# A change to a kernel

A Trainium2 kernel in Tile. Each change is traced through the code before it is run; then its result is given, and at the end why.

## The inputs

From the reference program:

~~~python
D_MODEL = 1024
BATCH = 1
SEQ = 512
DEPTH = 1
CHUNK = 64
N_META = 16
HEAD_DIM = 64
D_RW = D_MODEL // 2
H_RW = D_RW // HEAD_DIM
D_FX = D_MODEL // 2
H_FX = D_FX // HEAD_DIM
LORA_W = 64
LORA_A = 64
LORA_G = 128
D_FF = 4 * D_MODEL
QBLK = 128
C_RW = 3 * D_RW + LORA_W + LORA_A + LORA_G
C_FX = 3 * D_FX + H_FX
C_GATE = 2 * D_MODEL
C_IN = C_RW + C_FX + C_GATE
NORM_EPS = 1e-6
GN_EPS = 64e-5
DECAY_OFFSET = 0.5
kernel_name = "rwkv7_fox_gated_hybrid_trunk"
_drawn_inputs = setup_inputs
def setup_inputs(seed: int = 0) -> dict:
    key = jax.random.key(seed)
    ks = jax.random.split(key, 26)
    nrm = lambda k, shape, s: jax.random.normal(k, shape, jnp.float32) * s
    L = DEPTH
    return {
        "x": nrm(ks[0], (BATCH, SEQ, D_MODEL), 1.0),
        "meta": nrm(ks[1], (N_META, D_MODEL), 1.0),
        "norm_mix": 1.0 + nrm(ks[2], (L, D_MODEL), 0.02),
        "w_in": nrm(ks[3], (L, D_MODEL, C_IN), D_MODEL ** -0.5),
        "b_gate": nrm(ks[4], (L, C_GATE), 0.1),
        "b_f": 1.0 + nrm(ks[5], (L, H_FX), 0.5),
        "tm_mu": jax.random.uniform(ks[6], (L, C_RW), jnp.float32),
        "w0": jax.random.uniform(ks[7], (L, D_RW), jnp.float32, -4.0, 1.0),
        "w_lora_up": nrm(ks[8], (L, LORA_W, D_RW), LORA_W ** -0.5),
        "a0": nrm(ks[9], (L, D_RW), 0.1),
        "a_lora_up": nrm(ks[10], (L, LORA_A, D_RW), LORA_A ** -0.5),
        "g_lora_up": nrm(ks[11], (L, LORA_G, D_RW), LORA_G ** -0.5),
        "k_k": 0.85 + nrm(ks[12], (L, D_RW), 0.05),
        "k_a": 1.0 + nrm(ks[13], (L, D_RW), 0.05),
        "r_k": nrm(ks[14], (L, H_RW, HEAD_DIM), 0.1),
        "lnx_g": 1.0 + nrm(ks[15], (L, D_RW), 0.02),
        "lnx_b": nrm(ks[16], (L, D_RW), 0.02),
        "q_gain": 1.0 + nrm(ks[17], (L, HEAD_DIM), 0.02),
        "k_gain": 1.0 + nrm(ks[18], (L, HEAD_DIM), 0.02),
        "w_out_rw": nrm(ks[19], (L, D_RW, D_MODEL), D_RW ** -0.5),
        "w_out_fx": nrm(ks[20], (L, D_FX, D_MODEL), D_FX ** -0.5),
        "w_o": nrm(ks[21], (L, D_MODEL, D_MODEL), D_MODEL ** -0.5),
        "norm_mlp": 1.0 + nrm(ks[22], (L, D_MODEL), 0.02),
        "w_up": nrm(ks[23], (L, D_MODEL, D_FF), D_MODEL ** -0.5),
        "w_down": nrm(ks[24], (L, D_FF, D_MODEL), D_FF ** -0.5),
    }
def setup_inputs(seed=0):
    import zlib
    import numpy as np
    out = dict(_drawn_inputs(seed))
    spreads = {}
    factors = {'norm_mix': 3.954,
     'b_gate': 3.612,
     'a0': 4.921,
     'k_k': 64.0,
     'k_a': 3.592,
     'lnx_g': 186.686,
     'lnx_b': 196.254,
     'q_gain': 38.164,
     'k_gain': 38.022,
     'norm_mlp': 12.945}
    for name, (base, spread) in spreads.items():
        noise = np.random.default_rng([zlib.crc32(name.encode()), seed]).standard_normal(out[name].shape)
        drawn = base * np.exp(spread * noise) if base else spread * noise
        out[name] = __import__('jax').numpy.asarray(drawn.astype(out[name].dtype))
    for name, factor in factors.items():
        out[name] = (out[name] * factor).astype(out[name].dtype)
    return out
~~~

## The kernel

This version passes the check below.

~~~python
import math
from contextlib import ExitStack
import concourse.bass as bass
import concourse.tile as tile
from concourse import mybir
from concourse._compat import with_exitstack
F32 = mybir.dt.float32
F32R = mybir.dt.float32r
BF16 = mybir.dt.bfloat16
I32 = mybir.dt.int32
AF = mybir.ActivationFunctionType
ALU = mybir.AluOpType
AX = mybir.AxisListType
PSUM = bass.MemoryType.PSUM
DRAM = bass.MemoryType.DRAM
T = 528
NM = 16
S = 512
TP = 576
PADT = TP - T
NCH = 9
NBG = 16
HOLD = ["inv0"]*8+["inv1"]*8
GB = 2
HT = T // 2
KB = 8
CDEC = math.exp(-0.5)
C_MU = 0
C_W0 = 14
C_A0 = 18
C_KK = 22
C_KA = 26
C_RK = 30
C_LG = 34
C_LB = 38
C_QG = 42
C_KG = 43
C_BG = 44
C_BF = 60
C_GN = 61
N_PAR = 69
B_LORA = 0
B_GD = 1
B_FL = 2
B_PAIR = 3
B_GATE = 3 + 24
def bc(ap, dim, n):
    shape = list(ap.shape)
    shape.insert(dim, n)
    return ap.unsqueeze(dim).to_broadcast(shape)
@with_exitstack
def kernel_body(ctx, tc, ht, x, win, par, cst, gain, lora, wout, wo, wup, wdn, out, dbg=None):
    nc = tc.nc
    dbg = dbg or {}
    mm = nc.tensor.matmul
    act = nc.scalar.activation
    V, G, A = nc.vector, nc.gpsimd, nc.scalar
    def dump(name, ap):
        if name in dbg:
            nc.sync.dma_start(dbg[name], ap)
    cp = ctx.enter_context(tc.tile_pool(name="cp", bufs=1))
    wp = ctx.enter_context(tc.tile_pool(name="wp", bufs=2))
    dr = ctx.enter_context(tc.tile_pool(name="dr", bufs=1, space=DRAM))
    xs = []
    cs = cp.tile([128, 4, 128], F32, name="cs")
    pr = cp.tile([128, N_PAR], F32, name="pr")
    ident, ones_blk, tmask, cmask = (cs[:, i, :] for i in range(4))
    pr1 = cp.tile([128, 14], F32, name="pr1")
    prh = cp.tile([128, 4, 4], F32, name="prh")
    qg8 = cp.tile([128, 1], F32, name="qg8")
    eps = cp.tile([128, 1], F32, name="eps")
    smask = cp.tile([128, NCH, 64], BF16, name="smask")
    def rsqrt(x, pool, tag, shape, iters=3):
        y = pool.tile(shape, F32, name=tag + "y", tag=tag + "y")
        w = pool.tile(shape, F32, name=tag + "w", tag=tag + "w")
        V.tensor_scalar(y.bitcast(I32), x.bitcast(I32), -0.5, float(0x5F3759DF), ALU.mult, ALU.add)
        c = 1.0
        for _ in range(iters):
            V.tensor_tensor(w, x, y, ALU.mult)
            V.tensor_tensor(w, w, y, ALU.mult)
            V.scalar_tensor_tensor(y, w, 3.0 * c * c, y, ALU.subtract, ALU.mult)
            c = -2.0 * c ** 3
        V.tensor_scalar(y, y, 1.0 / c, None, ALU.mult)
        return y
    def load_h(src, low, tag, bufs, behind=None):
        raw = wp.tile([128, 512], F32, name=tag + "raw", bufs=bufs[0])
        nc.sync.dma_start(raw, src)
        hi = wp.tile([128, 512], F32R, name=tag + "hi", bufs=bufs[1])
        lo = wp.tile([128, 512], F32R, name=tag + "lo", bufs=bufs[2])
        c = A.copy(hi, raw)
        if behind is not None:
            after(c, behind)
        low.tensor_tensor(lo, raw, hi.bitcast(F32), ALU.subtract)
        return hi, lo
    def load_w(src, low=V):
        return [load_h(src[:, 512 * j:512 * j + 512], low, "w", (3, 3, 3)) for j in range(2)]
    def wk(w, k):
        return [x[:, 128 * (k % 4):128 * (k % 4) + 128] for x in w[k // 4]]
    def after(ins, prev):
        tc.add_manual_dep(ins.ins, prev.ins.name, mybir.DependencyInfo(mybir.DependencyClass.NoSync, mybir.DependencyReason.DATA),
                          reason="one accumulation at a time")
    def pinned(prev):
        p = nc.scalar.preload_act_table_set("natural_log_exp_and_others")
        after(p, prev)
        return p
    def split(hi, lo, x):
        A.copy(hi, x)
        V.tensor_tensor(lo, x, hi.bitcast(F32), ALU.subtract)
    def passes(w, x):
        return ((w[0], x[0]), (w[0], x[1]), (w[1], x[0]))
    yp = ctx.enter_context(tc.tile_pool(name="yp", bufs=1))
    y_rw = yp.tile([128, 4, S], F32, name="y_rw")
    y_fx = yp.tile([128, 4, S], F32, name="y_fx")
    gates_d = [dr.tile([128, S], F32, name=f"gd{i}") for i in range(16)]
    with ExitStack() as st:
        up = st.enter_context(tc.tile_pool(name="up", bufs=1))
        ps = st.enter_context(tc.tile_pool(name="ps", bufs=2, space=PSUM))
        def ppj(name="ppj"):
            return ps.tile([128, 512], F32, name=name, tag="pj", bufs=2)
        def pat(name="pat"):
            return ps.tile([128, 512], F32, name=name, tag="at", bufs=2)
        def psm(name="psm"):
            return ps.tile([128, 512], F32, name=name, tag="sm", bufs=3)
        def pbg(name="pbg"):
            return ps.tile([128, 512], F32, name=name, tag="bg", bufs=1)
        uhi = up.tile([128, KB, T], F32R, name="uhi")
        ulo = up.tile([128, KB, T], F32R, name="ulo")
        U = (uhi, ulo)
        V.memset(eps, 1e-6)
        nc.scalar.preload_act_table_set("natural_log_exp_and_others")
        with tc.tile_pool(name="xp", bufs=2) as xp:
            ones = xp.tile([128, 128], F32, name="ones", bufs=1)
            V.memset(ones, 1.0)
            xt = xp.tile([128, 2, KB, HT], F32, name="xt", bufs=1)
            for t in range(2):
                for c in range(4):
                    nc.sync.dma_start(xt[:, t, 2 * c:2 * c + 2, :].rearrange("p a b -> p (a b)"), ht[t, c])
                if t == 0:
                    nc.sync.dma_start(pr, par)
                    w_first = load_w(win[B_FL], G)
            nc.sync.dma_start(cs.rearrange("p a b -> p (a b)"), cst)
            rss = []
            for t in range(2):
                pq = psm("pss")[:, :HT]
                for c in range(4):
                    sq = xp.tile([128, 2, HT], F32, name="sq", bufs=3)
                    act(sq, xt[:, t, 2 * c:2 * c + 2, :], AF.Square)
                    if c == 0:
                        acc = xp.tile([128, HT], F32, name="acc")
                        V.tensor_tensor(acc, sq[:, 0, :], sq[:, 1, :], ALU.add)
                    else:
                        for k in range(2):
                            V.tensor_tensor(acc, acc, sq[:, k, :], ALU.add)
                mm(pq, ones, acc, start=True, stop=True)
                rs = xp.tile([128, HT], F32, name="rs")
                act(rs, pq, AF.Ln, bias=eps, scale=1.0 / 1024)
                act(rs, rs, AF.Exp, scale=-0.5)
                rss.append(rs)
            for t in range(2):
                tk = slice(HT * t, HT * t + HT)
                for c in range(4):
                    for k in range(2 * c, 2 * c + 2):
                        V.scalar_tensor_tensor(xt[:, t, k, :], xt[:, t, k, :], pr[:, C_GN + k:C_GN + k + 1], rss[t], ALU.mult, ALU.mult)
                    kk = slice(2 * c, 2 * c + 2)
                    A.copy(uhi[:, kk, tk], xt[:, t, kk, :])
                    (V, G)[c % 2].tensor_tensor(ulo[:, kk, tk], xt[:, t, kk, :], uhi[:, kk, tk].bitcast(F32), ALU.subtract)
        V.tensor_scalar(pr1, pr[:, C_MU:C_MU + 14], -1.0, 1.0, ALU.mult, ALU.add)
        V.tensor_scalar(prh[:, 0, :], pr[:, C_W0:C_W0 + 4], 0.5, None, ALU.mult)
        V.tensor_scalar(prh[:, 1, :], pr[:, C_A0:C_A0 + 4], 0.5, None, ALU.mult)
        V.tensor_scalar(prh[:, 2, :], pr[:, C_KA:C_KA + 4], 0.5, None, ALU.mult)
        V.tensor_scalar(prh[:, 3, :], pr[:, C_KA:C_KA + 4], -0.5, 1.0, ALU.mult, ALU.add)
        V.tensor_scalar(qg8, pr[:, C_QG:C_QG + 1], 0.125, None, ALU.mult)
        G.memset(smask, 1.0)
        G.memset(smask[:, :, 0:1], 0.0)
        def proj(blk, evac, parts=((0, HT), (HT, T)), w=None):
            w = w or load_w(win[blk], G)
            for a0, a1 in parts:
                po = ppj("pj")[:, :a1 - a0]
                n = 0
                for k in range(KB):
                    for a, b in passes(wk(w, k), U):
                        mm(po, a, b[:, k, a0:a1], start=n == 0, stop=n == 23)
                        n += 1
                evac(po, slice(a0, a1))
        SEQ = ((NM, T),)
        rp = st.enter_context(tc.tile_pool(name="rp", bufs=1))
        def tshift(blk, dst):
            tm = rp.tile([128, 1 + T], F32, name="tm")
            V.memset(tm[:, 0:1], 0.0)
            def evac(po, sl):
                act(tm[:, sl.start + 1:sl.stop + 1], po, AF.Copy, scale=pr[:, C_MU + blk:C_MU + blk + 1])
                V.scalar_tensor_tensor(dst[:, sl], po, pr1[:, blk:blk + 1], tm[:, sl], ALU.mult, ALU.add)
            return evac
        fF = rp.tile([8, T], F32, name="fF", tag="lc")
        fF_d = dr.tile([8, T], F32, name="fF_d")
        f0 = rp.tile([8, T], F32, name="f0", tag="tha")
        f1 = rp.tile([8, T], F32, name="f1", tag="sq")
        proj(B_FL, lambda po, sl: act(f0[:, sl], po[:8], AF.Identity, bias=pr[:8, C_BF:C_BF + 1]), w=w_first)
        V.scalar_tensor_tensor(f1, f0, -1.0, f0, ALU.mult, ALU.max)
        act(f1, f1, AF.Exp, scale=-1.0)
        act(f1, f1, AF.Ln, bias=1.0)
        V.scalar_tensor_tensor(f1, f0, 0.0, f1, ALU.min, ALU.subtract)
        V.memset(f0, 1.0)
        V.tensor_tensor_scan(fF, f0, f1, 0.0, ALU.mult, ALU.add)
        nc.sync.dma_start(fF_d, fF)
        dump("F", fF)
        lhi = cp.tile([128, 2, T], F32R, name="lhi")
        llo = cp.tile([128, 2, T], F32R, name="llo")
        for blk in (B_LORA, B_GD):
            lf = rp.tile([128, TP], F32, name="lf", tag="okk")
            proj(blk, tshift(12 + blk, lf))
            if blk == B_LORA:
                act(lf[:64, :T], lf[:64, :T], AF.Tanh)
            else:
                act(lf[:, :T], lf[:, :T], AF.Tanh, scale=0.5)
                V.tensor_scalar(lf[:, :T], lf[:, :T], 0.5, 0.5, ALU.mult, ALU.add)
            split(lhi[:, blk, :], llo[:, blk, :], lf[:, :T])
        fp = st.enter_context(tc.tile_pool(name="fp", bufs=1))
        Tt = rp.tile([128, 2, NCH, 64], F32, name="Tt")
        G.memset(Tt, 0.0)
        def fox_features(p):
            def normed(blk, parts, gcol, name, aug, off):
                f = fp.tile([128, T], F32, name="ff", tag="ff")
                sq = fp.tile([128, T], F32, name="fsq", tag="fsq")
                def evac(po, sl):
                    s_ = act(sq[:, sl], po, AF.Square)
                    V.tensor_copy(f[:, sl], po)
                    pq = pat("pssq")[:, :sl.stop - sl.start]
                    mm(pq, ones_blk, sq[:, sl], start=True, stop=True)
                    pin = pinned(s_)
                    after(act(sq[:, sl], pq, AF.Ln, bias=eps, scale=1.0 / 64), pin)
                proj(blk, evac, parts)
                c0 = parts[0][0]
                act(sq[:, c0:], sq[:, c0:], AF.Exp, scale=-0.5)
                tiles = []
                for e in range(2):
                    hs = slice(64 * e, 64 * e + 64)
                    t = fp.tile([66, T - c0], F32, name=f"{name}{e}")
                    V.scalar_tensor_tensor(t[:64, :], f[hs, c0:], gcol[hs], sq[hs, c0:], ALU.mult, ALU.mult)
                    G.memset(t[64:66, :], off)
                    nc.sync.dma_start(t[aug:aug + 1, :], fF_d[2 * p + e:2 * p + e + 1, c0:])
                    tiles.append(t)
                return tiles
            b0 = B_PAIR + 6 * p
            q = normed(b0, SEQ, qg8, "qa", 64, -1.0)
            k = normed(b0 + 1, ((0, HT), (HT, T)), pr[:, C_KG:C_KG + 1], "ka", 65, 1.0)
            vf = fp.tile([128, T], F32, name="vf", tag="ff")
            proj(b0 + 2, lambda po, sl: A.copy(vf[:, sl], po))
            vt = fp.tile([128, 4, 128], F32, name="vt")
            vm = fp.tile([16, 128], F32, name="vm")
            pv = pat("pv")
            for j in range(4):
                nc.tensor.transpose(pv[:, 128 * j:128 * j + 128], vf[:, NM + 128 * j:NM + 128 * j + 128], ident)
            A.copy(vt.rearrange("p a b -> p (a b)"), pv)
            pvm = pat("pvm")
            nc.tensor.transpose(pvm[:16, :128], vf[:, :NM], ident)
            A.copy(vm, pvm[:16, :128])
            return q, k, vt, vm
        def attention(p, q, k, vt, vm):
            for i in range(4):
                n = NM + 128 * (i + 1)
                for e in range(2):
                    parts = [(0, n)] if n <= 512 else [(0, n - 256), (n - 256, n)]
                    scs, nms = [], []
                    for a, b in parts:
                        sc = pat("psc")[:, :b - a]
                        mm(sc, q[e][:, 128 * i:128 * i + 128], k[e][:, a:b], start=True, stop=True)
                        if b == n:
                            V.tensor_tensor(sc[:, b - a - 128:], sc[:, b - a - 128:], cmask, ALU.add)
                        nm = fp.tile([128, 1], F32, name="nm", bufs=4)
                        V.tensor_reduce(nm, sc, AX.X, ALU.max, negate=True)
                        scs.append(sc)
                        nms.append(nm)
                    if len(parts) == 2:
                        V.tensor_tensor(nms[0], nms[0], nms[1], ALU.min)
                    pe = fp.tile([128, T], F32, name="pe", bufs=2)
                    rsum = fp.tile([128, 2], F32, name="rsum", bufs=3)
                    for x, (a, b) in enumerate(parts):
                        act(pe[:, a:b], scs[x], AF.Exp, bias=nms[0], accum_out=rsum[:, x:x + 1])
                    if len(parts) == 2:
                        V.tensor_tensor(rsum[:, 0:1], rsum[:, 0:1], rsum[:, 1:2], ALU.add)
                    V.reciprocal(rsum[:, 0:1], rsum[:, 0:1])
                    V.tensor_scalar(pe[:, :n], pe[:, :n], rsum[:, 0:1], None, ALU.mult)
                    pt = pat("ppt")
                    ptm = pt[:16, 384:] if i < 3 else pat("ppm")[:16, :128]
                    nc.tensor.transpose(ptm, pe[:, :NM], ident)
                    for j in range(i + 1):
                        nc.tensor.transpose(pt[:, 128 * j:128 * j + 128], pe[:, NM + 128 * j:NM + 128 * j + 128], ident)
                    pT = fp.tile([128, 5, 128], F32, name="pT")
                    V.tensor_copy(pT[:, :i + 1, :].rearrange("p a b -> p (a b)"), pt[:, :128 * (i + 1)])
                    A.copy(pT[:16, 4, :], ptm)
                    hs = slice(64 * e, 64 * e + 64)
                    py = pat("py")
                    mm(py[hs, :128], vm[:, hs], pT[:16, 4, :], start=True, stop=False)
                    for j in range(i + 1):
                        mm(py[hs, :128], vt[:, j, hs], pT[:, j, :], start=False, stop=j == i)
                    A.copy(y_fx[hs, p, 128 * i:128 * i + 128], py[hs, :128])
        def v9(t):
            return t.rearrange("p (a b) -> p a b", b=64)
        def rw_prepare(g, pend):
            st_ = [Pair(2 * g + j, pend) for j in range(2)]
            for q in st_:
                q.decay()
                q.proj_k()
                q.proj_r()
                q.keys()
                q.proj_v()
                q.rows()
                q.scores()
            return [(q.L, q.Bm, q.bkT, q.ov, q.bv, q.lw) for q in st_]
        def pad(t):
            G.memset(t[:, :PADT], 0.0)
            return t[:, PADT:]
        class Pair:
            def __init__(self, p, pend):
                self.p, self.pend, self.b0 = p, pend, B_PAIR + 6 * p + 3
            def col(self, base):
                return pr[:, base + self.p:base + self.p + 1]
            def decay(self):
                p = self.p
                lw = [wp.tile([128, 2, 128], F32R, name=f"lw{i}", bufs=2) for i in range(2)]
                lraw = wp.tile([128, 512], F32, name="wraw", bufs=3)[:, :256]
                nc.sync.dma_start(lraw, lora[p])
                split(lw[0].rearrange("p a c -> p (a c)"), lw[1].rearrange("p a c -> p (a c)"), lraw)
                self.lw = lw
                def lora_up(rows, dst, bias):
                    for a0, a1 in ((0, HT), (HT, T)):
                        po = ppj("pup")[:, :HT]
                        for n, (a, b) in enumerate(passes([x[rows, 0, :] for x in lw], [x[rows, 0, a0:a1] for x in (lhi, llo)])):
                            mm(po, a, b, start=n == 0, stop=n == 2)
                        act(dst[:, a0:a1], po, AF.Tanh, bias=bias, scale=0.5)
                self.sg = sg = rp.tile([128, TP], F32, name="sg")
                sgr = pad(sg)
                lora_up(slice(0, 64), sgr, prh[:, 0, p:p + 1])
                self.tha = rp.tile([128, TP], F32, name="tha")
                lora_up(slice(64, 128), pad(self.tha), prh[:, 1, p:p + 1])
                V.tensor_scalar(sgr, sgr, 0.5, 0.5, ALU.mult, ALU.add)
                self.lc = lc = rp.tile([128, TP], F32, name="lc")
                V.tensor_tensor_scan(lc, smask.rearrange("p a b -> p (a b)"), sg, 0.0, ALU.mult, ALU.add)
                self.P = P = rp.tile([128, NCH, 64], F32, name="P")
                act(P.rearrange("p a b -> p (a b)"), lc, AF.Exp, scale=-CDEC)
                act(lc, lc, AF.Exp, scale=CDEC)
                V.tensor_copy(self.pend[:, p % 2, :], P[:, :, 63])
            def proj_k(self):
                self.okk = rp.tile([128, TP], F32, name="okk")
                proj(self.b0, tshift(3 * self.p, pad(self.okk)))
            def proj_r(self):
                self.orr = rp.tile([128, TP], F32, name="orr")
                proj(self.b0 + 1, tshift(3 * self.p + 1, pad(self.orr)))
            def proj_v(self):
                self.ov = rp.tile([128, TP], F32, name="ov", bufs=2)
                proj(self.b0 + 2, tshift(3 * self.p + 2, pad(self.ov)))
            def keys(self):
                p = self.p
                okr, thr, kp, pinv = self.okk[:, PADT:], self.tha[:, PADT:], self.sg, v9(self.lc)
                self.sq = sq = rp.tile([128, TP], F32, name="sq")
                s_ = act(sq[:, :T], okr, AF.Square, scale=self.col(C_KK))
                for hc in (slice(0, HT), slice(HT, T)):
                    pq = ppj("pkk")[:, :HT]
                    mm(pq, ones_blk, sq[:, hc], start=True, stop=True)
                    V.tensor_scalar(sq[:, hc], pq, 1e-24, None, ALU.max)
                pin = pinned(s_)
                after(act(sq[:, :T], sq[:, :T], AF.Ln), pin)
                act(sq[:, :T], sq[:, :T], AF.Exp, scale=-0.5)
                V.tensor_scalar(kp[:, PADT:], thr, prh[:, 2, p:p + 1], prh[:, 3, p:p + 1], ALU.mult, ALU.add)
                V.tensor_tensor(kp[:, PADT:], kp[:, PADT:], okr, ALU.mult)
                V.scalar_tensor_tensor(okr, okr, self.col(C_KK), sq[:, :T], ALU.mult, ALU.mult)
                kkn, kp3, tha3 = v9(self.okk), v9(kp), v9(self.tha)
                self.BK = BK = rp.tile([128, NCH, 3, 64], F32, name="BK", tag="BK")
                V.scalar_tensor_tensor(BK[:, :, 2, :], kkn, 0.5, pinv, ALU.mult, ALU.mult)
                V.scalar_tensor_tensor(BK[:, :, 0, :], tha3, 1.0, BK[:, :, 2, :], ALU.add, ALU.mult)
                A.copy(BK[:, :, 2, :], BK[:, :, 0, :])
                G.tensor_tensor(BK[:, :, 1, :], kp3, pinv, ALU.mult)
            def rows(self):
                kkn, r3, P, kp, sq = v9(self.okk), v9(self.orr), self.P, self.sg, self.sq
                self.L = []
                for e in range(2):
                    hs = slice(64 * e, 64 * e + 64)
                    l1 = rp.tile([128, NCH, 128], F32, name=f"L{e}", bufs=2)
                    V.scalar_tensor_tensor(l1[hs, :, 1:64], kkn[hs, :, 1:64], -1.0, P[hs, :, 0:63], ALU.mult, ALU.mult)
                    V.tensor_scalar(l1[hs, :, 0:1], kkn[hs, :, 0:1], -1.0, None, ALU.mult)
                    V.tensor_tensor(l1[hs, :, 64:128], r3[hs], P[hs], ALU.mult)
                    self.L.append(l1)
                G.tensor_tensor(sq[:, :S], self.orr[:, 64:], kp[:, 64:], ALU.mult)
                rkb = rp.tile([128, 128], F32, name="rkb")
                V.tensor_scalar(rkb, ones_blk, self.col(C_RK), None, ALU.mult)
                bp = ppj("pbn")
                mm(bp, rkb, sq[:, :S], start=True, stop=True)
                self.bv = bv = rp.tile([128, S], F32, name="bv", bufs=2)
                V.tensor_tensor(bv, bp, self.ov[:, 64:], ALU.mult)
                act(bv, bv, AF.Identity, bias=self.col(C_LB))
            def scores(self):
                BK, L = self.BK, self.L
                self.Bm = Bm = rp.tile([128, NCH, 128], F32, name="Bm", bufs=2)
                for c0 in range(0, NCH, 3):
                    for e in range(2):
                        hs, os = slice(64 * e, 64 * e + 64), slice(64 - 64 * e, 128 - 64 * e)
                        sp = psm("psr").rearrange("p (a b) -> p a b", b=128)
                        for j in range(3):
                            mm(sp[:, j, :], BK[hs, c0 + j, e:e + 2, :].rearrange("p a b -> p (a b)"), L[e][hs, c0 + j, :], start=True, stop=True)
                        V.tensor_tensor(Bm[hs, c0:c0 + 3, :], sp[hs, :3, :], bc(tmask[hs], 1, 3), ALU.mult)
                        V.tensor_tensor(L[e][os, c0:c0 + 3, :], sp[os, :3, :], bc(tmask[os], 1, 3), ALU.mult)
                self.bkT = bkT = rp.tile([128, 2, NCH, 64], F32, name="bkT", bufs=2)
                for c0, c1 in ((0, 3), (3, 6), (6, 9)):
                    part = BK[:, c0:c1].rearrange("p a b c -> p a (b c)")
                    G.tensor_tensor(part, part, self.P[:, c0:c1, 63:64].to_broadcast([128, c1 - c0, 192]), ALU.mult)
                    for e in range(2):
                        hs = slice(64 * e, 64 * e + 64)
                        pb = v9(psm("pbt"))
                        for c in range(c0, c1):
                            nc.tensor.transpose(pb[:, c - c0, :], BK[hs, c, e:e + 2, :].rearrange("p a b -> p (a b)"), ident[hs, hs])
                        A.copy(bkT[:, e, c0:c1, :], pb[:, :c1 - c0, :])
        def rw_inverse(Bms):
            n2 = 2 * NCH
            Ain = rp.tile([128, 32, 32], F32, name="Ain", tag="Ain")
            G.memset(Ain, 0.0)
            for qd in range(4):
                rs_ = slice(32 * qd, 32 * qd + 32)
                o = 32 * (qd % 2)
                for pr_ in range(2):
                    m_ = A.copy(Ain[rs_, :, NCH * pr_:NCH * pr_ + NCH].rearrange("p t n -> p n t"), Bms[pr_][rs_, :, o:o + 32])
            marks[f"inv{len(marks)}"] = m_
            AX_ = rp.tile([128, 2, 32, 32], F32, name="AX", tag="BK")
            At, X = AX_[:, 0], AX_[:, 1]
            V.transpose(At, Ain)
            G.memset(X, 0.0)
            G.memset(X.rearrange("p a b -> p (a b)")[:, 0:1024:33], 1.0)
            tmp = rp.tile([128, 256], F32, name="tmp", tag="yT")
            for s in range(31):
                m, w = 31 - s, s + 1
                t3 = tmp[:, :m * w].rearrange("p (a b) -> p a b", b=w)
                V.tensor_tensor(t3, At[:, s + 1:, s:s + 1].to_broadcast([128, m, w]), bc(X[:, s, :w], 1, m), ALU.mult)
                V.tensor_tensor(X[:, s + 1:, :w], X[:, s + 1:, :w], t3, ALU.add)
            Tn = At
            V.transpose(Tn, X.rearrange("p t j -> p j t"))
            TT = rp.tile([128, 32, 32], F32, name="TT", tag="Ain")
            V.transpose(TT, X)
            Tt2 = Tt.rearrange("p a b c -> p (a b) c")
            for qd in range(4):
                rs_ = slice(32 * qd, 32 * qd + 32)
                o = 32 * (qd % 2)
                A.copy(Tt2[rs_, :, o:o + 32], TT[rs_, :, :n2].rearrange("p t n -> p n t"))
            W = rp.tile([128, n2, 32], F32, name="W", tag="orr")
            for pr_ in range(2):
                pw = psm("pw")[:, :NCH * 32].rearrange("p (a b) -> p a b", b=32)
                for c in range(NCH):
                    for e in range(2):
                        r0, r1 = slice(64 * e, 64 * e + 32), slice(64 * e + 32, 64 * e + 64)
                        mm(pw[r1, c, :], Bms[pr_][r0, c, 32:64], Tn[r0, :, NCH * pr_ + c], start=True, stop=True)
                for e in range(2):
                    r1 = slice(64 * e + 32, 64 * e + 64)
                    A.copy(W[r1, NCH * pr_:NCH * pr_ + NCH], pw[r1])
            for pr_ in range(2):
                pw2 = psm("pw2")[:, :NCH * 32].rearrange("p (a b) -> p a b", b=32)
                for c in range(NCH):
                    for e in range(2):
                        r0, r1 = slice(64 * e, 64 * e + 32), slice(64 * e + 32, 64 * e + 64)
                        mm(pw2[r0, c, :], W[r1, NCH * pr_ + c, :], TT[r1, :, NCH * pr_ + c], start=True, stop=True)
                for e in range(2):
                    r0 = slice(64 * e, 64 * e + 32)
                    A.copy(Tt[r0, pr_, :, 32:64], pw2[r0])
        def rw_chain(g, pend, prs):
            y = y_rw[:, 2 * g:2 * g + 2, :].rearrange("p a (b c) -> p a b c", c=64)
            def new_uv(c):
                uv = rp.tile([128, 2, 2, 2, 64], F32, name="uv", bufs=2)
                pv = psm("pvt").rearrange("p (a b) -> p a b", b=128)
                for pr_ in range(2):
                    nc.tensor.transpose(pv[:64, pr_, :], prs[pr_][3][:, 64 * c:64 * c + 64], ident)
                for e in range(2):
                    os = slice(64 - 64 * e, 128 - 64 * e)
                    A.copy(uv[os, :, e, :, :], bc(pv[:64, :2, 64 * e:64 * e + 64], 1, 2))
                return uv
            uv = new_uv(0)
            for e in range(2):
                V.memset(uv[64 * e:64 * e + 64, 1, e, :, :], 0.0)
            hss = [slice(0, 64), slice(64, 128)]
            for c in range(NCH):
                ch = psm("pch")[:, :384].rearrange("p (a b c) -> p a b c", b=2, c=64)
                for pr_ in range(2):
                    for e, hs in enumerate(hss):
                        mm(ch[hs, 0, pr_, :], prs[pr_][0][e][:, c, :64], uv[:, 1, e, pr_, :], start=True, stop=True)
                Rs = rp.tile([128, 2, 64], F32, name="Rs", bufs=2)
                V.tensor_copy(Rs, ch[:, 0])
                for pr_ in range(2):
                    for hs in hss:
                        mm(ch[hs, 1, pr_, :], Tt[hs, pr_, c, :], Rs[hs, pr_], start=True, stop=True)
                for e, hs in enumerate(hss):
                    V.tensor_copy(uv[hs, 0, e], ch[hs, 1])
                if c < NCH - 1:
                    nxt = new_uv(c + 1)
                    for pr_ in range(2):
                        for e, hs in enumerate(hss):
                            mm(ch[hs, 2, pr_, :], prs[pr_][2][:, e, c, :], uv[:, 0, e, pr_, :], start=True, stop=True)
                    SP = rp.tile([128, 2, 64], F32, name="SP", bufs=2)
                    for e, hs in enumerate(hss):
                        G.tensor_tensor(SP[hs], uv[hs, 1, e], pend[hs, :, c:c + 1].to_broadcast([64, 2, 64]), ALU.mult)
                    for e, hs in enumerate(hss):
                        V.tensor_tensor(nxt[hs, 1, e], ch[hs, 2], SP[hs], ALU.add)
                if c > 0:
                    py = v9(psm("pyy"))
                    last = [None, None]
                    for pr_ in range(2):
                        for e, hs in enumerate(hss):
                            m1 = mm(py[hs, pr_, :], prs[pr_][0][e][:, c, 64:128], uv[:, 1, e, pr_, :], start=True, stop=False)
                            if last[e] is not None:
                                after(m1, last[e])
                            last[e] = mm(py[hs, pr_, :], prs[pr_][1][hs, c, 64:128], uv[hs, 0, e, pr_, :], start=False, stop=True)
                    A.copy(y[:, :, c - 1, :], py[:, :2, :])
                if c in (4, 8):
                    group_norm(g, y[:, :, c - 4:c, :], c - 4, prs)
                if c < NCH - 1:
                    uv = nxt
        def group_norm(g, y, c0, prs):
            st1 = rp.tile([128, 2, 4], F32, name="st1")
            V.tensor_reduce(st1, y, AX.X, ALU.add)
            V.tensor_scalar(st1, st1, 1.0 / 64, None, ALU.mult)
            V.tensor_tensor(y, y, bc(st1, 3, 64), ALU.subtract)
            ysq = rp.tile([128, 2, 4, 64], F32, name="ysq", tag="tha")
            act(ysq, y, AF.Square)
            st2 = rp.tile([128, 2, 4], F32, name="st2")
            V.tensor_reduce(st2, ysq, AX.X, ALU.add)
            V.tensor_scalar(st2, st2, 1.0 / 64, 64e-5, ALU.mult, ALU.add)
            rs = rsqrt(st2, rp, "rsg", [128, 2, 4])
            V.tensor_tensor(y, y, bc(rs, 3, 64), ALU.mult)
            for pr_ in range(2):
                p = 2 * g + pr_
                yT = rp.tile([128, 4, 64], F32, name="yT", bufs=1)
                pt = ppj("pyt").rearrange("p (a b) -> p a b", b=128)
                for i in range(4):
                    nc.tensor.transpose(pt[:64, i, :], y[:, pr_, i, :], ident)
                for e in range(2):
                    A.copy(yT[64 * e:64 * e + 64], pt[:64, :, 64 * e:64 * e + 64])
                yf = yT.rearrange("p a b -> p (a b)")
                V.scalar_tensor_tensor(yf, yf, pr[:, C_LG + p:C_LG + p + 1], prs[pr_][4][:, 64 * c0:64 * c0 + 256], ALU.mult, ALU.add)
                po = ppj("pg")[:, :256]
                lw = prs[pr_][5]
                for n, (a, b) in enumerate(passes([x[:, 1, :] for x in lw], [x[:, 1, NM + 64 * c0:NM + 64 * c0 + 256] for x in (lhi, llo)])):
                    mm(po, a, b, start=n == 0, stop=n == 2)
                V.tensor_tensor(y_rw[:, p, 64 * c0:64 * c0 + 256], yf, po, ALU.mult)
        def gates():
            for i in range(16):
                po = pbg("pg") if i < NBG or i % 3 == 0 else ppj("pg")
                n = 0
                for kh in range(2):
                    w = load_h(win[B_GATE + i][:, 512 * kh:512 * kh + 512], G, "g", (2, 2, 2), marks.get(HOLD[i]))
                    for k in range(4):
                        for a, b in passes([x[:, 128 * k:128 * k + 128] for x in w], U):
                            mm(po, a, b[:, 4 * kh + k, NM:], start=n == 0, stop=n == 23)
                            n += 1
                gt = wp.tile([128, S], F32, name="gt", bufs=1)
                act(gt, po, AF.Identity, bias=pr[:, C_BG + i:C_BG + i + 1])
                nc.sync.dma_start(gates_d[i], gt)
        marks = {}
        for g in range(2):
            pend = rp.tile([128, 2, NCH], F32, name="pend")
            prs = rw_prepare(g, pend)
            rw_inverse([x[1] for x in prs])
            ff = fox_features(2 * g)
            rw_chain(g, pend, prs)
            attention(2 * g, *ff)
            ff = fox_features(2 * g + 1)
            attention(2 * g + 1, *ff)
        gates()
        dump("y_rw", y_rw.rearrange("p a b -> p (a b)"))
        dump("y_fx", y_fx.rearrange("p a b -> p (a b)"))
    hp = ctx.enter_context(tc.tile_pool(name="hp", bufs=1))
    hres = hp.tile([128, 4, 1024], F32, name="hres")
    yhi = hp.tile([128, KB, S], F32R, name="yhi", tag="zhi")
    ylo = hp.tile([128, KB, S], F32R, name="ylo", tag="zlo")
    ps = ctx.enter_context(tc.tile_pool(name="ps2", bufs=4, space=PSUM))
    def ppo():
        return ps.tile([128, 512], F32, name="po")
    def ppd():
        return ps.tile([128, 512], F32, name="pd")
    with ExitStack() as st:
        mp = st.enter_context(tc.tile_pool(name="mp", bufs=1))
        for j, src in enumerate((y_rw, y_fx)):
            for k in range(4):
                split(yhi[:, 4 * j + k, :], ylo[:, 4 * j + k, :], src[:, k, :])
        mhi = mp.tile([128, KB, S], F32R, name="mhi")
        mlo = mp.tile([128, KB, S], F32R, name="mlo")
        for m in range(KB):
            w = load_w(wout[m])
            pp = []
            for br in range(2):
                g = mp.tile([128, S], F32, name=f"gl{br}", bufs=2)
                nc.sync.dma_start(g, gates_d[8 * br + m])
                act(g, g, AF.Tanh, scale=0.5)
                po = ppo()
                n = 0
                for k in range(4 * br, 4 * br + 4):
                    for a, b in passes(wk(w, k), (yhi, ylo)):
                        mm(po, a, b[:, k, :], start=n == 0, stop=n == 11)
                        n += 1
                V.scalar_tensor_tensor(g, g, 1.0, po, ALU.add, ALU.mult)
                pp.append(g)
            G.tensor_tensor(pp[0], pp[0], pp[1], ALU.add)
            merged = act(mhi[:, m, :], pp[0], AF.Copy, scale=0.5)
            V.scalar_tensor_tensor(mlo[:, m, :], pp[0], 0.5, mhi[:, m, :].bitcast(F32), ALU.mult, ALU.subtract)
        M = (mhi, mlo)
        wohi = mp.tile([128, KB, 512], F32R, name="wohi")
        wolo = mp.tile([128, KB, 512], F32R, name="wolo")
        gB = mp.tile([128, 1024], F32, name="gB2")
        nc.sync.dma_start(gB, gain.to_broadcast([128, 1024]))
        for i in range(4):
            nc.sync.dma_start(hres[:, i, :], x[128 * i:128 * i + 128, :])
        zhi = hp.tile([128, KB, S], F32R, name="zhi", tag="zhi")
        zlo = hp.tile([128, KB, S], F32R, name="zlo", tag="zlo")
        pin = pinned(merged)
        early = []
        for j in range(2):
            we = yp.tile([128, 2, 2, 512], F32R, name=f"we{j}", tag=("y_rw", "y_fx")[j])
            for x in range(2):
                raw = wp.tile([128, 512], F32, name="wraw", bufs=3)
                nc.sync.dma_start(raw, wup[j][:, 512 * x:512 * x + 512])
                split(we[:, x, 0, :], we[:, x, 1, :], raw)
            early.append([(we[:, x, 0, :], we[:, x, 1, :]) for x in range(2)])
        pd = [ppo() for i in range(4)]
        for b2 in range(4):
            w = load_w(wo[0, b2])
            for i, b1 in [(i, b1) for b1 in range(2) for i in range(4)] if b2 < 3 else [(i, b1) for i in range(4) for b1 in range(2)]:
                k = 2 * b2 + b1
                for n, (a, b) in enumerate(passes(M, w[b1])):
                    mm(pd[i], a[:, k, 128 * i:128 * i + 128], b, start=k == 0 and n == 0, stop=k == 7 and n == 2)
        for k in range(KB):
            raw = wp.tile([128, 512], F32, name="wraw", bufs=3)
            nc.sync.dma_start(raw, wo[1, k // 2][:, 512 * (k % 2):512 * (k % 2) + 512])
            split(wohi[:, k, :], wolo[:, k, :], raw)
        ssb = mp.tile([128, 4], F32, name="ssb")
        for i in range(4):
            hr = hres[:, i, :512]
            V.tensor_tensor(hr, hr, pd[i], ALU.add)
            xt = mp.tile([128, 1024], F32, name="xt2", bufs=2)
            act(xt[:, :512], hr, AF.Square, accum_out=ssb[:, i:i + 1])
            V.tensor_scalar(ssb[:, i:i + 1], ssb[:, i:i + 1], 1.0 / 1024, 1e-6, ALU.mult, ALU.add)
        for i in range(4):
            po = ppo()
            n = 0
            for k in range(KB):
                for a, b in passes(M, (wohi, wolo)):
                    mm(po, a[:, k, 128 * i:128 * i + 128], b[:, k, :], start=n == 0, stop=n == 23)
                    n += 1
            hr = hres[:, i, :]
            V.tensor_tensor(hr[:, 512:], hr[:, 512:], po, ALU.add)
            xt = mp.tile([128, 1024], F32, name="xt2", bufs=2)
            ss = mp.tile([128, 1], F32, name="ss2", bufs=2)
            act(xt[:, 512:], hr[:, 512:], AF.Square, accum_out=ss)
            a_ = act(ss, ss, AF.Ln, bias=ssb[:, i:i + 1], scale=1.0 / 1024)
            after(a_, pin)
            act(ss, ss, AF.Exp, scale=-0.5)
            tk = slice(128 * i, 128 * i + 128)
            for j in range(2):
                cols, kk = slice(512 * j, 512 * j + 512), slice(4 * j, 4 * j + 4)
                V.scalar_tensor_tensor(xt[:, cols], hr[:, cols], ss, gB[:, cols], ALU.mult, ALU.mult)
                pt = ppd().rearrange("p (b c) -> p b c", c=128)
                for k in range(4):
                    nc.tensor.transpose(pt[:, k, :], xt[:, 512 * j + 128 * k:512 * j + 128 * k + 128], ident)
                A.copy(zhi[:, kk, tk], pt)
                V.tensor_tensor(zlo[:, kk, tk], pt, zhi[:, kk, tk].bitcast(F32), ALU.subtract)
        dump("hres", hres.rearrange("p a b -> p (a b)"))
    Z = (zhi, zlo)
    with ExitStack() as st:
        dp = st.enter_context(tc.tile_pool(name="dp", bufs=1))
        for hh in range(2):
            fhi = dp.tile([128, 16, S], F32R, name="fhi")
            flo = dp.tile([128, 16, S], F32R, name="flo")
            F = (fhi, flo)
            def up_part(w, po, t0, t1):
                n = 0
                for k in range(KB):
                    for a, b in passes(wk(w, k), Z):
                        mm(po[:, t0:t1], a, b[:, k, t0:t1], start=n == 0, stop=n == 23)
                        n += 1
            def up_evac(b_, po):
                r = dp.tile([128, 512], F32, name="r", bufs=2)
                act(r, po, AF.Relu)
                s2 = dp.tile([128, 512], F32, name="s2", bufs=2)
                V.scalar_tensor_tensor(s2, po, 0.0, r, ALU.max, ALU.mult)
                A.copy(fhi[:, b_, :], s2)
                V.tensor_tensor(flo[:, b_, :], s2, fhi[:, b_, :].bitcast(F32), ALU.subtract)
            first = 0
            if hh == 0:
                ws, pos = early + [load_w(wup[2])], [ppo() for i in range(3)]
                for w, po in zip(ws, pos):
                    up_part(w, po, 0, 256)
                for b_ in range(3):
                    up_part(ws[b_], pos[b_], 256, 512)
                    up_evac(b_, pos[b_])
                first = 3
            for b_ in range(first, 16):
                w = load_w(wup[16 * hh + b_])
                po = ppo()
                up_part(w, po, 0, 512)
                up_evac(b_, po)
            for ch in range(2):
                pd = [ppd() for i in range(4)]
                for b2 in range(8):
                    w = load_w(wdn[hh, ch, b2])
                    for i, b1 in [(i, b1) for b1 in range(2) for i in range(4)] if b2 < 7 else [(i, b1) for i in range(4) for b1 in range(2)]:
                        b_ = 2 * b2 + b1
                        for n, (a, b) in enumerate(passes(F, w[b1])):
                            mm(pd[i], a[:, b_, 128 * i:128 * i + 128], b, start=b_ == 0 and n == 0, stop=b_ == 15 and n == 2)
                for i in range(4):
                    hr = hres[:, i, 512 * ch:512 * ch + 512]
                    V.tensor_tensor(hr, hr, pd[i], ALU.add)
                    if hh == 1:
                        nc.sync.dma_start(out[128 * i:128 * i + 128, 512 * ch:512 * ch + 512], hr)
def host_layout(x, meta, norm_mix, w_in, b_gate, b_f, tm_mu, w0, w_lora_up, a0, a_lora_up, g_lora_up, k_k, k_a, r_k,
                lnx_g, lnx_b, q_gain, k_gain, w_out_rw, w_out_fx, w_o, norm_mlp, w_up, w_down):
    import numpy as np
    def blocks(w):
        n = w.shape[1] // 128
        return w.reshape(8, 128, n, 128).transpose(2, 1, 0, 3).reshape(n, 128, 1024)
    w = w_in[0]
    rw, fx, gt = w[:, :1792], w[:, 1792:1792 + 1544], w[:, 1792 + 1544:]
    fl = np.zeros((1024, 128), w.dtype)
    fl[:, :8] = fx[:, 1536:]
    cols = [rw[:, 1536:], fl]
    for p in range(4):
        s = slice(128 * p, 128 * p + 128)
        cols += [fx[:, 512 * j:512 * j + 512][:, s] for j in (0, 1, 2)]
        cols += [rw[:, 512 * j:512 * j + 512][:, s] for j in (1, 0, 2)]
    win = blocks(np.concatenate(cols + [gt], axis=1))
    mu = tm_mu[0]
    par = []
    for p in range(4):
        for j in (1, 0, 2):
            par.append(mu[512 * j + 128 * p:512 * j + 128 * p + 128])
    par += [mu[1536:1664], mu[1664:1792]]
    for v in (w0[0], a0[0], k_k[0], k_a[0], r_k[0].reshape(-1), lnx_g[0], lnx_b[0]):
        par += list(v.reshape(4, 128))
    par += [np.concatenate([q_gain[0]] * 2), np.concatenate([k_gain[0]] * 2)]
    par += list(b_gate[0].reshape(16, 128))
    bf = np.zeros(128, b_f.dtype)
    bf[:8] = b_f[0]
    par.append(bf)
    par += list(norm_mix[0].reshape(8, 128))
    i = np.arange(128)
    tm = np.concatenate([(i[:, None] % 64) < i[None, :64], (i[:, None] % 64) <= i[None, :64]], axis=1)
    cst = np.concatenate([np.eye(128), i[:, None] // 64 == i[None, :] // 64, tm,
                          np.where(i[None, :] > i[:, None], -1e30, 0.0)], axis=1).astype(np.float32)
    wo_ = np.concatenate([w_out_rw[0], w_out_fx[0]], axis=0)
    wd = w_down[0].reshape(2, 8, 2, 128, 2, 512).transpose(0, 4, 1, 3, 2, 5).reshape(2, 2, 8, 128, 1024)
    return {
        "ht": np.concatenate([meta, x[0]], axis=0).T.reshape(4, 2, 128, 2, HT).transpose(3, 0, 2, 1, 4).reshape(2, 4, 128, 2 * HT),
        "x": x[0],
        "win": win,
        "par": np.stack(par, axis=1),
        "cst": cst,
        "gain": norm_mlp,
        "lora": np.stack([np.concatenate([w_lora_up[0], a_lora_up[0]], axis=0), g_lora_up[0]], axis=1)
        .reshape(128, 2, 4, 128).transpose(2, 0, 1, 3).reshape(4, 128, 256),
        "wout": blocks(wo_),
        "wo": w_o[0].reshape(4, 2, 128, 2, 512).transpose(3, 0, 2, 1, 4).reshape(2, 4, 128, 1024),
        "wup": blocks(w_up[0]),
        "wdn": wd,
    }
def kernel(**inputs):
    import numpy as np
    import concourse.bacc as bacc
    from concourse.bass_utils import run_bass_kernel_spmd
    packed = host_layout(**{k: np.asarray(v) for k, v in inputs.items()})
    nc = bacc.Bacc("TRN2", target_bir_lowering=False, num_devices=1)
    arrays, args = {}, []
    for name, a in packed.items():
        a = np.ascontiguousarray(a)
        arrays[f"in_{name}"] = a
        args.append(nc.dram_tensor(f"in_{name}", a.shape, mybir.dt.from_np(a.dtype), kind="ExternalInput").ap())
    out = nc.dram_tensor("out_0", (S, 1024), F32, kind="ExternalOutput").ap()
    with tile.TileContext(nc) as tc:
        kernel_body(tc, *args, out)
    r = run_bass_kernel_spmd(nc, [arrays], core_ids=[0])
    return r.results[0]["out_0"].reshape(1, S, 1024)
~~~

## The check

Each version is built for the chip and then run in the instruction-level simulator with its race detector on. The run must end, and the outputs must be finite and agree with the reference within bounds. A version can fail by a data race, a semaphore race, a deadlock, NaN or inf, wrong values, a read of memory that it has not written, or a refusal by the build. The simulator fills memory that was never written with NaN and refuses most reads of bytes that still belong to an earlier tile. Tile gives a tile its slot at its first write; tiles of one tag take their slots in the order in which the code first writes them, while other ready work may be reordered; a deadlock over slots is found when the kernel is built.

## Change 1, to the kernel above

~~~diff
--- before.py
+++ after.py
@@ -22,6 +22,12 @@
 NBG = 16
 HOLD = ["inv0"]*8+["inv1"]*8
 GB = 2
+BGB = 1
+ATB = 2
+PTB = 1
+SMB = 2
+PIPE = 1
+MRG = 1
 HT = T // 2
 KB = 8
 CDEC = math.exp(-0.5)
@@ -118,11 +124,13 @@
         def ppj(name="ppj"):
             return ps.tile([128, 512], F32, name=name, tag="pj", bufs=2)
         def pat(name="pat"):
-            return ps.tile([128, 512], F32, name=name, tag="at", bufs=2)
+            return ps.tile([128, 512], F32, name=name, tag="at", bufs=ATB)
+        def ppt(name="ppt"):
+            return ps.tile([128, 512], F32, name=name, tag="pt", bufs=PTB) if PTB else pat(name)
         def psm(name="psm"):
-            return ps.tile([128, 512], F32, name=name, tag="sm", bufs=3)
+            return ps.tile([128, 512], F32, name=name, tag="sm", bufs=SMB)
         def pbg(name="pbg"):
-            return ps.tile([128, 512], F32, name=name, tag="bg", bufs=1)
+            return ps.tile([128, 512], F32, name=name, tag="bg", bufs=BGB)
         uhi = up.tile([128, KB, T], F32R, name="uhi")
         ulo = up.tile([128, KB, T], F32R, name="ulo")
         U = (uhi, ulo)
@@ -257,44 +265,54 @@
             A.copy(vm, pvm[:16, :128])
             return q, k, vt, vm
         def attention(p, q, k, vt, vm):
-            for i in range(4):
+            def scored(i, e):
                 n = NM + 128 * (i + 1)
-                for e in range(2):
-                    parts = [(0, n)] if n <= 512 else [(0, n - 256), (n - 256, n)]
-                    scs, nms = [], []
-                    for a, b in parts:
-                        sc = pat("psc")[:, :b - a]
-                        mm(sc, q[e][:, 128 * i:128 * i + 128], k[e][:, a:b], start=True, stop=True)
-                        if b == n:
-                            V.tensor_tensor(sc[:, b - a - 128:], sc[:, b - a - 128:], cmask, ALU.add)
-                        nm = fp.tile([128, 1], F32, name="nm", bufs=4)
-                        V.tensor_reduce(nm, sc, AX.X, ALU.max, negate=True)
-                        scs.append(sc)
-                        nms.append(nm)
-                    if len(parts) == 2:
-                        V.tensor_tensor(nms[0], nms[0], nms[1], ALU.min)
-                    pe = fp.tile([128, T], F32, name="pe", bufs=2)
-                    rsum = fp.tile([128, 2], F32, name="rsum", bufs=3)
-                    for x, (a, b) in enumerate(parts):
-                        act(pe[:, a:b], scs[x], AF.Exp, bias=nms[0], accum_out=rsum[:, x:x + 1])
-                    if len(parts) == 2:
-                        V.tensor_tensor(rsum[:, 0:1], rsum[:, 0:1], rsum[:, 1:2], ALU.add)
-                    V.reciprocal(rsum[:, 0:1], rsum[:, 0:1])
-                    V.tensor_scalar(pe[:, :n], pe[:, :n], rsum[:, 0:1], None, ALU.mult)
-                    pt = pat("ppt")
-                    ptm = pt[:16, 384:] if i < 3 else pat("ppm")[:16, :128]
-                    nc.tensor.transpose(ptm, pe[:, :NM], ident)
-                    for j in range(i + 1):
-                        nc.tensor.transpose(pt[:, 128 * j:128 * j + 128], pe[:, NM + 128 * j:NM + 128 * j + 128], ident)
-                    pT = fp.tile([128, 5, 128], F32, name="pT")
-                    V.tensor_copy(pT[:, :i + 1, :].rearrange("p a b -> p (a b)"), pt[:, :128 * (i + 1)])
-                    A.copy(pT[:16, 4, :], ptm)
-                    hs = slice(64 * e, 64 * e + 64)
-                    py = pat("py")
-                    mm(py[hs, :128], vm[:, hs], pT[:16, 4, :], start=True, stop=False)
-                    for j in range(i + 1):
-                        mm(py[hs, :128], vt[:, j, hs], pT[:, j, :], start=False, stop=j == i)
-                    A.copy(y_fx[hs, p, 128 * i:128 * i + 128], py[hs, :128])
+                parts = [(0, n)] if n <= 512 else [(0, n - 256), (n - 256, n)]
+                scs, nms = [], []
+                for a, b in parts:
+                    sc = pat("psc")[:, :b - a]
+                    mm(sc, q[e][:, 128 * i:128 * i + 128], k[e][:, a:b], start=True, stop=True)
+                    if b == n:
+                        V.tensor_tensor(sc[:, b - a - 128:], sc[:, b - a - 128:], cmask, ALU.add)
+                    nm = fp.tile([128, 1], F32, name="nm", bufs=4)
+                    V.tensor_reduce(nm, sc, AX.X, ALU.max, negate=True)
+                    scs.append(sc)
+                    nms.append(nm)
+                if len(parts) == 2:
+                    V.tensor_tensor(nms[0], nms[0], nms[1], ALU.min)
+                pe = fp.tile([128, T], F32, name="pe", bufs=2)
+                rsum = fp.tile([128, 2], F32, name="rsum", bufs=3)
+                for x, (a, b) in enumerate(parts):
+                    act(pe[:, a:b], scs[x], AF.Exp, bias=nms[0], accum_out=rsum[:, x:x + 1])
+                if len(parts) == 2:
+                    V.tensor_tensor(rsum[:, 0:1], rsum[:, 0:1], rsum[:, 1:2], ALU.add)
+                V.reciprocal(rsum[:, 0:1], rsum[:, 0:1])
+                V.tensor_scalar(pe[:, :n], pe[:, :n], rsum[:, 0:1], None, ALU.mult)
+                return pe
+            def mixed(i, e, pe):
+                pt = ppt("ppt")
+                pm = pat("ppm") if i == 3 or not MRG else pt
+                ptm = pt[:16, 384:] if i < 3 else pm[:16, :128]
+                nc.tensor.transpose(ptm, pe[:, :NM], ident)
+                for j in range(i + 1):
+                    nc.tensor.transpose(pt[:, 128 * j:128 * j + 128], pe[:, NM + 128 * j:NM + 128 * j + 128], ident)
+                pT = fp.tile([128, 5, 128], F32, name="pT")
+                V.tensor_copy(pT[:, :i + 1, :].rearrange("p a b -> p (a b)"), pt[:, :128 * (i + 1)])
+                A.copy(pT[:16, 4, :], ptm)
+                hs = slice(64 * e, 64 * e + 64)
+                py = (pm[:, 128:256] if i == 3 else pm[:, 384:512]) if MRG else ppt("py")[:, :128]
+                mm(py[hs], vm[:, hs], pT[:16, 4, :], start=True, stop=False)
+                for j in range(i + 1):
+                    mm(py[hs], vt[:, j, hs], pT[:, j, :], start=False, stop=j == i)
+                A.copy(y_fx[hs, p, 128 * i:128 * i + 128], py[hs])
+            todo = [(i, e) for i in range(4) for e in range(2)]
+            ready = []
+            for i, e in todo:
+                ready.append((i, e, scored(i, e)))
+                if len(ready) > PIPE:
+                    mixed(*ready.pop(0))
+            for x in ready:
+                mixed(*x)
         def v9(t):
             return t.rearrange("p (a b) -> p a b", b=64)
         def rw_prepare(g, pend):
~~~

### Trace

1. The hunks in order.
 - Constants: adds `BGB = 1`, `ATB = 2`, `PTB = 1`, `SMB = 2`, `PIPE = 1`, `MRG = 1`.
 - PSUM helpers: `pat` keeps 2 slots, a new `ppt` has tag "pt" with 1 slot, `psm` falls from 3 slots to 2, and `pbg` keeps 1.
 - `attention`: the body splits into `scored(i, e)` and `mixed(i, e, pe)`. The transposes move from tag "at" to "pt", except that of `ptm` at i=3, which stays in "at", and `py` moves into columns 384:512 of `pt` (i<3) or columns 128:256 of `pm` (i=3).
 - Driver: `todo`/`ready` runs one score step ahead of the mix. It touches `pe` (2 slots), `rsum` (3), `nm` (4) and `pT` (1).

2. PSUM space. Each tile is [128, 512] F32, 2048 bytes, which is one bank. The sum is pj 2 + at 2 + pt 1 + sm 2 + bg 1 = 8 banks. The Trainium skill's PSUM page gives 8 banks per partition, so the pool fits exactly. "ps2" opens after `st` has closed, with two tags of 4 slots, again 8 banks. SBUF tiles keep their tags and sizes.

3. Does "sm" with 2 slots deadlock in `rw_chain`? First writes run `pvt(0)`, `ch(0)`, `pvt(1)`, `ch(1)`, `pvt(2)`, `pyy(1)`, `ch(2)`, and so on.
 - c=0: `pvt(0)` is freed by the two `A.copy(uv[os, ...])`. `ch(0)` stays live through `V.tensor_tensor(nxt[hs, 1, e], ch[hs, 2], ...)`, and `pvt(1)` takes the other slot. Two are live.
 - c=4: `pvt(5)` must be copied into the uv slot last used by uv(3). The last reader of uv(3) is in the `pyy(3)` group, which precedes `ch(4)` in the tag's order, so it already had its slot. Then `pyy(4)` takes the slot of `pvt(5)` or `ch(4)`, and needs only uv(4), `L` and `Bm`. Two are live at most.
 - c=8: no `nxt`; `ch(8)` is freed by `V.tensor_copy(uv[hs, 0, e], ch[hs, 1])`, and `pyy(8)` follows.
 No tile waits for one written later in the tag, so the chain closes.

4. Other `psm` users. The two `pss` tiles of the norm are each read by `act(rs, pq, AF.Ln, ...)` and may both be live in 2 slots. In `scores`, each `sp` is read by two vector multiplies and then done; each `pb` ends at `A.copy(bkT...)`. `pw` and `pw2` are freed by copies into `W` and `Tt`, and these copies need no other sm tile. None needs three slots.

5. Driver loop by hand.
 - Trip (0,0): `ready` has length 1, no mix. Trip (0,1): length 2, so `mixed(0,0)` pops.
 - Middle trip (2,0): `scored(2,0)`, then `mixed(1,1)`.
 - Last trip (3,1): `scored(3,1)`, then `mixed(3,0)`. The tail loop runs `mixed(3,1)`.
 All eight pairs are mixed once. The tuple (i, e, pe) unpacks correctly. `n`, `parts` and `scs` stay inside `scored`; `mixed` uses none of them. The `x` of `for x in ready` is local to `attention`, so the outer argument `x` is untouched.

6. Does `pe` with 2 slots hold? At (1,0), the exp first writing pe(1,0) needs the slot of pe(0,0). Its last readers are the transposes in `mixed(0,0)`, traced before that write. At (3,1), the slot belongs to pe(2,1), read by `mixed(2,1)`, also earlier. Two values wait at most. `nm` and `rsum` have their last reads inside `scored`, so 4 and 3 slots suffice for the two `nm` and one `rsum` of each call.

7. Could "at", "pt" and `pe` close a cycle? For i=3, `parts` is [(0, 272), (272, 528)], so both at slots hold `psc` until the exps. Those exps of (3,1) wait on `mixed(2,1)`, where i<3 makes `pm = pt`, so no at slot is needed there. The at order is then psc×2 for (3,0), psc×2 for (3,1), pm(3,0), pm(3,1). pm(3,0) waits only on exps already satisfied. A following `pssq` or the next pair's `psc` comes after pm(3,1) in the tag. The single pt slot is freed by `A.copy(y_fx...)` for i<3, and by `V.tensor_copy(pT...)` for i=3. Neither waits on a later pt. `pT` with one slot waits for the previous value matmuls, which are earlier. No cycle appears.

8. Do shared columns of `pt` lose data for i<3? At i=0 the transposed block is 0:128; at i=2 blocks are 0:384. `ptm` is `pt[:16, 384:]`, and `py` is `pm[:, 384:512]`. For e=0 `py` occupies partitions 0:64 and overwrites `ptm`, but its first matmul reads `pT[:16, 4, :]`, made by `A.copy(pT[:16, 4, :], ptm)`. That is a tracked read before the write. For e=1 it occupies partitions 64:128, disjoint in bytes.

9. Does the `py` matmul collide with `V.tensor_copy(... pt[:, :128 * (i + 1)])`? The first matmul needs only the ACT copy and `vm`, so its operands do not order it behind the vector read. The PSUM page warns that a matmul write against a vector read of the same bank × quadrant raises a collision. Tile, however, tracks overlap per bank within a tensor and serialises pairs from two engines, even at disjoint columns. The vector read and the matmul touch one tile, so they are ordered. The same tracking separates the ACT read of `ptm` from the vector read.

10. Can `start=True` of `py` damage the bank? By the PSUM page it clears bits, not data, over the bank and written quadrants. The transposed blocks stay readable. The reverse danger is a transpose landing between `py`'s first and second matmul: it would clear the bits and the sum would restart. The transposes of `pt` depend only on `pe`, the slot and the identity, and stand earlier in the code. The first `py` matmul depends on the ptm transpose and an ACT copy after it, while the block transposes are ready together with that ptm transpose. Further, `py`'s second matmul reads `pT[:, 0, :]`, whose vector copy follows all the block transposes, and step 9's bank ordering puts that same copy before the first `py` matmul. So every transpose is before the group by dependence.

11. i=3: `pt` holds four blocks, 0:512. `ptm` is `pm[:16, :128]` and `py` is `pm[:, 128:256]`. The only earlier PE write to `pm` is the ptm transpose, and the first `py` matmul depends on its copy. The group runs one K=16 matmul and four K=128 ones, the last with `stop`. Nothing else writes `pm` meanwhile.

12. Operand shapes: `py[hs]` is [64, 128], matching `vm[:, hs]` against [16, 128] and `vt[:, j, hs]` against [128, 128]. The output start partition is 0 or 64. `A.copy(y_fx[hs, p, ...], py[hs])` reads just the 64 partitions written. `pT[:16, 4, :]` and blocks up to i are all written before use. The output is fp32 and the evacuation is on ACT, legal for PSUM.

13. Weighing: the riskiest new access is the `py` group inside the `pt` bank. It is closed by the bank-level ordering against `V.tensor_copy(pT[:, :i + 1, :]...)`, which itself follows every transpose. The 2-slot sm tag is closed by the two-live maximum in step 3. No fault was found; what remains is an unforeseen slot interaction. The forecast is a pass.

Verdict before the run: it passes the check (chance of passing: 90 in 100).

### Result

The version passed the check.

## Why change 1 passed

A near version deadlocked:

~~~text
DeadlockException: Deadlock detected!
Tile ppt_2108 (needed by I-2111, InstMatmult from kernel.py::297) is waiting for a slot of tag 'pt' of pool 'ps' (bufs=1); all of that tag's slots are held by ppm_2109.
Tile qa0_3469 (needed by I-3471, InstMemset from kernel.py::247) is waiting for a slot of tag 'qa0' (without tag= or offset=, a tile's tag is its name) of pool 'fp' (bufs=1); all of that tag's slots are held by qa0_2186.
Tile qa1_3473 (needed by I-3475, InstMemset from kernel.py::247) is waiting for a slot of tag 'qa1' (without tag= or offset=, a tile's tag is its name) of pool 'fp' (bufs=1); all of that tag's slots are held by qa1_2190.
[cut]
~~~

From that version to this one:

~~~diff
--- before.py
+++ after.py
@@ -23,4 +23,5 @@
 HOLD = ["inv0"]*8+["inv1"]*8
 GB = 2
+BGB = 1
 ATB = 2
 PTB = 1
@@ -130,5 +131,5 @@
             return ps.tile([128, 512], F32, name=name, tag="sm", bufs=SMB)
         def pbg(name="pbg"):
-            return ps.tile([128, 512], F32, name=name, tag="bg", bufs=1)
+            return ps.tile([128, 512], F32, name=name, tag="bg", bufs=BGB)
         uhi = up.tile([128, KB, T], F32R, name="uhi")
         ulo = up.tile([128, KB, T], F32R, name="ulo")
@@ -291,5 +292,5 @@
             def mixed(i, e, pe):
                 pt = ppt("ppt")
-                pm = ppt("ppm") if i == 3 or not MRG else pt
+                pm = pat("ppm") if i == 3 or not MRG else pt
                 ptm = pt[:16, 384:] if i < 3 else pm[:16, :128]
                 nc.tensor.transpose(ptm, pe[:, :NM], ident)
~~~

`mixed` at `i == 3` needs two PSUM tiles at once. The value sum `py = pm[:, 128:256]` lies in `pm`, and its second matmul reads `pT`, copied from `pt`. So `pm` cannot be released before `pt` has been written and read.

By the settled slot rule, a tile takes its slot at its first write. The first transpose writes `ptm = pm[:16, :128]`, so `pm` is placed before `pt`. In the near version, `pm = ppt("ppm")` drew both from tag "pt" with one slot. The message shows the result: `ppt_2108` waits while `ppm_2109` holds that slot. The `qa0` and `qa1` waits are likely downstream, since the next feature tiles need attention to finish with the old ones.

`pm = pat("ppm") if i == 3 or not MRG else pt` breaks the cycle. `pm` goes to "at", whose two slots are released by the exps that read the `psc` tiles, while `pt` has "pt" to itself and is released by `V.tensor_copy(pT[:, :i + 1, :]...)`. The look-ahead adds no cycle: both `psc` tiles of (3,1) precede pm(3,0), and their exps need only the `pe` slot that mixed(2,1) releases. For `i < 3`, `pm` is `pt`, so one tile suffices. Eight banks are still used: 2 + 2 + 1 + 2 + 1.

The trace in hindsight. The forecast was right. Step 7 decided it: it put pm(3,0) and pm(3,1) in "at", ordered them behind the `psc` tiles, and showed that the single "pt" slot waits on no later "pt" tile. Steps 3 and 4 closed the cut of "sm" to two slots. Step 13 named the `py` group in the `pt` bank as the riskiest access; the near version's message points instead to the slot tag of `pm`, which step 7 had covered. The pass settles the slot questions and, in the simulator, the sums sharing a bank. Collisions on the chip remain not run.

To carry over. When PSUM tiles are moved between tags, check whether two tiles that must be live together draw from one tag with too few slots, placing each at its first write rather than at its `tile()` call.
